# A change to a kernel

A Trainium2 kernel in raw Bass. Each change is traced through the code before it is run; then its result is given, and at the end why.

## The inputs

From the reference program:

~~~python
D_MODEL = 1024
BATCH = 1
SEQ = 1024
DEPTH = 2
DEC_BATCH = 8
DEC_SEQ = 16
PAST_LEN = 1024
CHUNK = 64
A_HEADS = 8
A_KV_HEADS = 2
A_GROUP = A_HEADS // A_KV_HEADS
HEAD_DIM = 64
A_Q = A_HEADS * HEAD_DIM
A_KV = A_KV_HEADS * HEAD_DIM
WINDOW = 128
WIN_CHUNKS = WINDOW // CHUNK
ROPE_DIM = HEAD_DIM // 4
ROPE_THETA = 500000.0
CONV_CH = D_MODEL // 2
CONV_W = 31
M_HEADS = 4
M_WIDTH = D_MODEL
M_DIM = M_WIDTH // M_HEADS
QK_CONV_W = 4
D_FF = 4 * D_MODEL
EVEN_IN = A_Q + 2 * A_KV + 2 * CONV_CH
EVEN_MIX = A_Q + CONV_CH
ODD_IN = 4 * M_WIDTH + 2 * M_HEADS
N_EVEN = (DEPTH + 1) // 2
N_ODD = DEPTH // 2
EPS = 1e-6
kernel_name = 'hybrid_streaming_swa_conformer_mlstm_step'
~~~

The reference program's inputs, by name, type and shape:

~~~text
x_prompt: float32 [1, 1024, 1024]
x_sample: float32 [8, 16, 1024]
cache_swa_k: float32 [1, 8, 128, 2, 64]
cache_swa_v: float32 [1, 8, 128, 2, 64]
state_conv: float32 [1, 8, 30, 512]
state_qk_conv: float32 [1, 8, 3, 2048]
state_mlstm_C: float32 [1, 8, 4, 256, 256]
state_mlstm_n: float32 [1, 8, 4, 256]
state_mlstm_m: float32 [1, 8, 4]
norm_mix_g: float32 [2, 1024]
norm_ffn_g: float32 [2, 1024]
norm_out_g: float32 [1024]
w_in_even: float32 [1, 1024, 1792]
attn_sink: float32 [1, 8]
conv_w: float32 [1, 31, 512]
conv_b: float32 [1, 512]
conv_ln_g: float32 [1, 512]
conv_ln_b: float32 [1, 512]
w_out_even: float32 [1, 1024, 1024]
w_in_odd: float32 [1, 1024, 4104]
qk_conv_w: float32 [1, 4, 2048]
qk_conv_b: float32 [1, 2048]
gate_b_i: float32 [1, 4]
gate_b_f: float32 [1, 4]
mlstm_norm_g: float32 [1, 1024]
w_out_odd: float32 [1, 1024, 1024]
w_ff1: float32 [2, 1024, 4096]
w_ff2: float32 [2, 4096, 1024]
~~~

## The kernel

This version passes the check below. Parts that the changes do not touch are left out, as marked.

~~~python
import concourse.bass as bass
from concourse import mybir
from contextlib import ExitStack
F32 = mybir.dt.float32
F32R = mybir.dt.float32r
ALU = mybir.AluOpType
ACT = mybir.ActivationFunctionType
AX = mybir.AxisListType.X
P = 128
D = 1024
KT = D // P
TP = 1024
NB, TB = 8, 16
T = TP + NB * TB
# ... lines 15 to 22 left out
SK = WIN + TB
# ... lines 24 to 27 left out
SLOT_IN = [2, 4, 3, 5]
# ... lines 29 to 34 left out
MD = 256
MA = MD + 1
LC = 128
NLC = TP // LC
QW = 4
QH = QW - 1
# ... lines 41 to 46 stand in the diff
U_OUT1 = U_HEAD + MH * 8
U_FF1 = U_OUT1 + 8
N_UNITS = U_FF1 + FC * 8
B_IN0, B_OUT0, B_FF0 = 0, 14, 22
B_GATE = B_FF0 + FC * 12
B_HEAD = B_GATE + 1
B_OUT1 = B_HEAD + MH * 8
B_FF1 = B_OUT1 + 8
B_END = B_FF1 + FC * 12
# ... lines 56 to 59 left out
C_LG = C_CB + CT
# ... lines 61 to 68 left out
NCOL = C_MH + MH * 16
K_ID, K_ONE, K_PERM, K_CAUS, K_BLK = range(5)
NK = 5
H_W, H_B, H_G, H_SEL = 0, 16, 20, 22
NH = H_SEL + P
NCS = 4
CS_USES = NB // NCS
SEQ = list(range(NLC - 1)) + [NLC, NLC - 1]
STREAMS = [[b] for b in range(NLC - 2)] + [[NLC - 2, NLC - 1], [], []]
# ... lines 78 to 84 stand in the diff
GATE_TO_EXP, GATE_ROWS = 20, 21
LOW = 6 * EXT + T
HIGH = (NLC + 1) * MA + 2 * QEXT + 2 * NB * P + 2 * MA + NCS * 2 * MA
def build(nc, t):
    es = ExitStack()
    with es:
        def sb(name, shape, dt=F32):
            return es.enter_context(nc.sbuf_tensor(name, shape, dt))
        def sem(name):
            return es.enter_context(nc.semaphore(name))
        cols = sb("cols", [P, NCOL])
        mats = sb("mats", [P, NK, P])
        head_par = sb("head_par", [P, NH])
        w_raw = sb("w_raw", [P, 2, D])
        w_hi = sb("w_hi", [P, 2, D], F32R)
        w_lo = sb("w_lo", [P, 2, D], F32R)
        a_hi = sb("a_hi", [P, KT, T], F32R)
        with nc.sbuf_tensor("a_lo", [P, KT, T], F32R) as a_lo:
            pass
        back = sb("back", [P, KT, T])
        low = sb("low", [P, LOW])
        rbc = sb("rbc", [P, T])
        mid = sb("mid", [P, 6784])
        with nc.sbuf_tensor("h_hi", [P, FK, T], F32R) as h_hi, nc.sbuf_tensor("h_lo", [P, FK, T], F32R) as h_lo:
            pass
        high = sb("high", [P, HIGH])
        psum = es.enter_context(nc.psum_tensor("psum", [P, 8, 512], F32))
        ident = mats[:, K_ID, :]
        ones = mats[:, K_ONE, :]
# ... lines 114 to 130 left out
        sq = take(T)
# ... lines 132 to 141 left out
        cos, sin, za, zs = take(T), take(T), take(T), take(T)
# ... lines 143 to 154 left out
        take = carve(low)
        mq, mk, mo, mv = take(2, T), take(2, T), take(2, T), take(2, T)
        ks = take(MD)
        take = carve(high)
        vaug = take(NLC + 1, MA)
        qext = take(2, QEXT)
# ... lines 161 to 167 stand in the diff
        mix = take(2, T)
        mneg = take(T)
        rows = mix[:, 0, :]
        eM = take(2, P)
        sT = take(2, P)
        tB = take(2, MA + 1)
# ... lines 174 to 180 stand in the diff
        wcb = take(MH, 16)
        wch = take(16)
        mend = take(16)
        ws8 = take(NB)
        sm = take(2, 8)
        wd = take(MH * 16)
        junk = take(MD)
        Q_INT, Q_WS, Q_G, Q_EM = range(4)
        cols_in, mats_in, cs_tab_in, cache_in, hist_in = [sem(n) for n in (
# ... lines 190 to 206 stand in the diff
                "hi", "mixed")]
        spilled, gates_act, gate_rows, g_out = sem("spilled"), sem("gates_act"), sem("gate_rows"), sem("gate_out")
        par_in, head_set, qconv, qsilu, osig, vtr, vcp = [sem("m_" + n) for n in (
            "par_in", "head_set", "conv", "silu", "ogate", "vtr", "vcopied")]
        qh_in = [sem(f"m_hist_in{i}") for i in range(4)]
        qh_out = [sem(f"m_hist_out{i}") for i in range(4)]
        es_done, e_done, st_done, intra_done, kw_done, ab_done, tb_done, num_done, c_done, cu_done, dn_done, ss_done, \
            sc_own, sc_done, hn_done, ht_done, mix_done = [sem("m_" + n) for n in (
                "scores", "decay", "gated", "intra", "kw", "numer", "inter_scaled", "num", "delta", "state", "den",
# ... lines 216 to 228 stand in the diff
        AX_R2 = AX_R1 + NT
        AX_GT = AX_R2 + NT
        AX_WC = AX_GT + 3
        AX_R3 = AX_WC + 1
        AX_R4 = AX_R3 + NT
# ... lines 234 to 265 left out
        def gain(m, k):
            return cols[:, C_G + KT * m + k:C_G + KT * m + k + 1]
# ... lines 268 to 272 left out
        def _(sp):
            def load(u, s, split):
                if split is not None:
                    sp.wait_ge(w_split, split)
                sp.dma_start(w_raw[:, s, :], t["wall"][u]).then_inc(w_in[s], 16)
# ... lines 278 to 280 left out
                for s in range(2):
                    load(2 * i + s, s, 2 * i + (s - 1))
            load(N_UNITS - 1, 0, N_UNITS - 2)
        @block.gpsimd
        def _(pool):
            def split(s, loads, units, used):
# ... lines 287 to 293 stand in the diff
                nc.gpsimd.tensor_tensor(w_lo[:, s, :], w_raw[:, s, :], w_hi[:, s, :].bitcast(F32), ALU.subtract)\
                    .then_inc(w_split, 1)
            def single(u, used):
                split(u % 2, u // 2 + 1, u + 1, used)
            def ff(u0, b0):
                before = [-1, 0] + FF_BLOCKS[:6]
                with pool.Fori(0, FC) as c:
                    for j in range(8):
                        u = u0 + j
                        split(u % 2, 4 * c + (u // 2 + 1), 8 * c + (u + 1), 12 * c + (b0 + before[j]))
            product_p = vc.rearrange("p b k -> p (b k)")
            product_s = kwm[:, 0, 0:NB * TB]
            def tap(n):
                j, r = POOL_TAPS[n]
                src, dst = ext[:, SLOT_IN[j], :], ext[:, j, :]
                sdst = sample(dst[:, TP:T], 0, TB)
                ssrc = src[:, HIST + TP:EXT].rearrange("p (b w) -> p b w", w=HIST + TB)[:, :, r:r + TB]
                w = cols[:, C_CW + CW * j + r:C_CW + CW * j + r + 1]
                if n == 0:
                    pool.wait_ge(cols_in, 16)
                    pool.wait_ge(pads, 1)
                    pool.wait_ge(hist_in, 16 * CT)
                    pool.wait_ge(ext_done, j + 1)
                    cb = cols[:, C_CB + j:C_CB + j + 1]
                    nc.gpsimd.tensor_scalar(dst[:, 0:TP], src[:, 0:TP], w, cb, ALU.mult, ALU.add)\
# ... lines 319 to 321 left out
                if n == CW:
                    pool.wait_ge(conv_done, 2 * (DVE_TAPS[3] + T3))
                m = 4 * n - 2
                parts = [(dst[:, 0:TP], src[:, r:r + TP], product_p),
# ... lines 326 to 342 left out
            pool.dma_start(vc[:, :, :], t["vcache"]).then_inc(vc_in, 16)
# ... lines 344 to 349 left out
            ff(U_FF0, B_FF0)
# ... lines 351 to 356 left out
            def head(h, last):
# ... lines 358 to 362 left out
                for p in range(NLC + 1):
                    s = p % 2
                    pool.wait_ge(ss_done, 9 * h + (p + 1))
                    nc.gpsimd.tensor_tensor(sm[:, s, 4:5], sm[:, s, 3:4], cols[:, C_POW:C_POW + 1], ALU.add)\
                        .then_inc(sc_own, 1)
                    pool.wait_ge(sc_own, 18 * h + (2 * p + 1))
                    nc.gpsimd.tensor_tensor(sm[:, s, 5:6], sm[:, s, 4:5], cols[:, C_POW + 1:C_POW + 2], ALU.pow)\
                        .then_inc(sc_own, 1)
# ... lines 371 to 376 stand in the diff
                        head_unit(p + 3)
            with pool.Fori(0, MH - 1) as h:
                head(h, False)
            head(MH - 1, True)
            with pool.Fori(0, 3) as i:
                for s in range(2):
# ... lines 383 to 388 stand in the diff
            tr = nc.tensor.transpose
            def passes(s, k, kk, b, hi, lo, first, last):
                z = 3 * (b % 2)
                n = 0
                for w, a in ((w_hi, hi), (w_hi, lo), (w_lo, hi)):
                    for i in range(NT):
                        r = mm(psum[:, z + i, 0:TN], w[:, s, k * P:(k + 1) * P], a[:, kk, tok(i)],
                               start=first and n == 0, stop=last and n == 2)
                    n += 1
                return r
            def unit(s, units, b, free, ready=None):
                pe.wait_ge(w_split, units)
                if free is not None:
                    pe.wait_ge(evicted, free)
                for k in range(KT):
                    if ready is not None:
                        ready(k)
                    r = passes(s, k, k, b, a_hi, a_lo, k == 0, k == KT - 1)
                r.then_inc(block_done, 1)
# ... lines 408 to 419 left out
            def token_sums(n, m):
                pe.wait_ge(ssq_done, KT * (m + 1))
                for i in range(NT):
                    aux(n + i, [(0, TN, (ones, ssq[:, tok(i)], True, True))])
            def split_ready(base, sums=None):
                def ready(k):
                    if sums and k == KT - 2:
                        token_sums(*sums)
                    pe.wait_ge(lo_done, base + k + 1)
                return ready
            def ff(u0, b0, base, sums):
                unit(u0 % 2, u0 + 1, b0, b0 - 1, split_ready(base, sums))
                def chunk(c):
                    for j in range(1, FK):
                        u, b = u0 + j, b0 + j
                        unit(u % 2, 8 * c + (u + 1), b, 12 * c + (b - 1))
                    for j in range(4):
                        u = u0 + FK + j
                        pe.wait_ge(w_split, 8 * c + (u + 1))
                        for o in range(2):
                            b = b0 + FK + 2 * j + o
                            pe.wait_ge(evicted, 12 * c + (b - 1))
                            for k in range(FK):
                                if j == 0 and o == 0:
                                    pe.wait_ge(h_done, FK * c + (FK * FC * (b0 > B_GATE) + k + 1 + ONE))
                                r = passes(u % 2, FK * o + k, k, b, h_hi, h_lo, k == 0, k == FK - 1)
                            r.then_inc(block_done, 1)
                with pe.Fori(0, FC - 1) as c:
                    chunk(c)
                    unit(u0 % 2, 8 * c + (u0 + 9), b0, 12 * c + (b0 + 11))
                chunk(FC - 1)
            pe.wait_ge(mats_in, 16)
            unit(0, 1, 0, None, split_ready(0))
            token_sums(AX_R0, 0)
            unit(1, 2, 1, None)
            with pe.Fori(1, 5) as i:
                for s in range(2):
                    unit(s, 2 * i + (s + 1), s, 2 * i + (s - 1))
            def rope(n, b, src):
                pe.wait_ge(evicted, b + 1)
                for i in range(NT):
                    aux(n + i, [(0, TN, (mats[:, K_PERM, :], src[:, tok(i)], True, True))])
            unit(0, 11, 10, 9)
# ... lines 463 to 469 left out
            for j in range(1, 4):
                unit((10 + j) % 2, 11 + j, 10 + j, 9 + j)
# ... lines 472 to 477 left out
            def scores(c, p):
# ... lines 479 to 481 left out
                if is_sample(c):
# ... lines 483 to 485 left out
                    pe.wait_ge(kc_done, 1)
# ... lines 487 to 496 left out
            def flip(c, p):
# ... lines 498 to 503 left out
                pe.sem_inc(pe_step, 1)
# ... lines 505 to 513 left out
            def weigh(c, p):
# ... lines 515 to 520 left out
                pe.sem_inc(pe_step, 1)
# ... lines 522 to 537 left out
            def layer_norm(n):
                if n == 2 * NCH + 1:
                    pe.wait_ge(conv_done, 2 * (DVE_TAPS[3] + T3))
                    pe.wait_ge(pool_conv, POOL_STEPS)
                    pe.wait_ge(ptb_done, 2 * NCH - 4)
                for g in {1: (0, 1), 3: (2,), 5: (3,), 6: (4,), 7: (5,)}.get(n - 2 * NCH, ()):
# ... lines 544 to 546 left out
                    if g >= NT:
                        pe.wait_ge(ln_sq, i + 1)
# ... lines 549 to 564 left out
            def normed_conv(k):
                if k == CT:
                    pe.wait_ge(ln_lo, NT)
# ... lines 568 to 582 left out
            pe.wait_ge(aux_read, AX_R3)
            def head(h, last):
# ... lines 585 to 605 left out
                def piece(m):
# ... lines 607 to 610 left out
                    if i == 0:
                        pe.wait_ge(w_split, 8 * h + (U_HEAD + j + 1))
# ... lines 613 to 616 left out
                    for k in range(KT):
                        for q, (w, a) in enumerate(((w_hi, a_hi), (w_hi, a_lo), (w_lo, a_hi))):
# ... lines 619 to 621 left out
                def scores(p):
# ... lines 623 to 627 left out
                    mm(psum[:, s, 0:P], head_par[0:MH, H_SEL:H_SEL + P], mneg[0:MH, q], start=True, stop=False)
                    mm(psum[:, s, 0:P], ident, mats[:, K_CAUS if c < NLC else K_BLK, :], start=False, stop=True)
# ... lines 630 to 643 left out
                def stream(b, c, first):
                    s = b % NCS
                    pe.wait_ge(cs_in[s], 16 * CS_USES * h + 16 * (b // NCS + 1))
                    for k in range(2):
                        r = mm(psum[:, STREAM_BANK, 0:MA], qx[:, k, b, :], csl[:, s, MA * k:MA * (k + 1)],
# ... lines 649 to 651 left out
                    pe.wait_ge(kwm_done, 8 * h + (b + 1))
                    if first:
                        pe.wait_ge(cu_done, 9 * h + (c + 2))
                    else:
                        pe.wait_ge(csu_done, 8 * h + (b + ONE))
                    for k in range(2):
                        r = mm(psum[:, 4 + k, 0:MA], kwm[:, b % 2, P * k:P * k + P], vaug[:, NLC, :],
                               start=True, stop=True)
                    r.then_inc(csc_done, 1)
# ... lines 661 to 670 left out
                pe.wait_ge(qx_done, h + 1)
                pe.wait_ge(evicted, 8 * h + (B_HEAD + 7))
                for p in range(NLC + 1):
# ... lines 674 to 679 left out
                    if c < NLC:
# ... lines 681 to 687 left out
                        if c >= 1:
                            pe.wait_ge(csu_done, 8 * h + (min(c + (c == NLC - 1), NB) + ONE))
# ... lines 690 to 699 left out
                if not last:
                    pe.wait_ge(mix_done, 9 * h + (9 + ONE))
                    pe.wait_ge(csu_done, 8 * h + (8 + ONE))
                    b = B_HEAD + 10
                    unit((U_HEAD + 2) % 2, 8 * h + (U_HEAD + 11), b, 8 * h + (b - 1))
            with pe.Fori(0, MH - 1) as h:
                head(h, False)
# ... lines 707 to 716 stand in the diff
            V = nc.vector
            for counted in [h_done, mix_done, csu_done, mix_out, cp_out] + cs_out + qh_out:
                dve.sem_inc(counted, ONE)
            def rest(m, k, n, src=None, g=None):
                dve.wait_ge(hi_done, n)
                src = x[:, k, :] if src is None else src
                V.scalar_tensor_tensor(out=a_lo[:, k, :], in0=src, scalar=1.0 if m is None else gain(m, k),
                                       in1=a_hi[:, k, :].bitcast(F32), op0=ALU.mult, op1=ALU.subtract)\
                    .then_inc(lo_done, 1)
            def add_squares(m, k):
                n = KT * m + k
                dve.wait_ge(sq_done, n + 1)
                q = (sq, hid)[k % 2]
                if k == 0:
                    V.tensor_copy(ssq[:, :], q).then_inc(ssq_done, 1)
                else:
                    dve.wait_ge(ssq_done, n)
                    V.tensor_tensor(ssq[:, :], ssq[:, :], q, ALU.add).then_inc(ssq_done, 1)
            def token_scale(n, m):
                for i in range(NT):
                    dve.wait_ge(aux_done, n + i + 1)
                    V.tensor_scalar(rbc[:, tok(i)], psum[:, 6 + (n + i) % 2, 0:TN], 1.0 / D, EPS, ALU.mult, ALU.add)\
                        .then_inc(aux_read, 1)
                dve.wait_ge(aux_read, n + NT)
                V.reciprocal(rbc[:, :], rbc[:, :]).then_inc(rsum_done, 1)
                dve.wait_ge(rbc_done, m + 1)
            def project(b, dst):
                dve.wait_ge(block_done, b + 1)
                V.tensor_tensor(by3(dst), out3(b), by3(rbc[:, :]), ALU.mult).then_inc(evicted, 1)
# ... lines 746 to 750 left out
            def ff(b0, m, last):
                hb = FK * FC * (b0 > B_GATE)
                def up(c, j):
                    dve.wait_ge(block_done, 12 * c + (b0 + j + 1))
                    dve.wait_ge(h_done, FK * c + (hb + j + ONE))
                    V.scalar_tensor_tensor(out=by3(hid), in0=out3(b0 + j), scalar=0.0, in1=by3(rbc[:, :]),
                                           op0=ALU.max, op1=ALU.mult).then_inc(evicted, 1)
                    dve.wait_ge(hsq_done, FK * c + (hb + j + 1))
                    V.tensor_tensor(h_lo[:, j, :], hid, h_hi[:, j, :].bitcast(F32), ALU.subtract).then_inc(h_done, 1)
                with dve.Fori(0, FC - 1) as c:
                    for j in range(FK):
                        up(c, j)
                    for k in range(KT):
                        residual(b0 + FK + k, 12 * c + (b0 + FK + k + 1), k)
                for j in range(FK):
                    up(FC - 1, j)
                for k in range(KT):
                    residual(b0 + FK + k, 12 * (FC - 1) + (b0 + FK + k + 1), k)
                    if not last:
                        rest(m, k, (m if m < 3 else m + 1) * KT + k + 1)
                    add_squares(m, k)
            dve.wait_ge(cols_in, 16)
            dve.wait_ge(mats_in, 16)
            for k in range(KT):
                rest(0, k, k + 1)
                add_squares(0, k)
            V.memset(ext[:, 2:CT + 2, 0:HIST], 0.0).then_inc(pads, 1)
            token_scale(AX_R0, 0)
            def glu(j):
                project(2 * j, za)
                project(2 * j + 1, zs)
                dve.wait_ge(sig_done, j + 1)
                e = ext[:, SLOT_IN[j], :]
                V.tensor_tensor(e[:, HIST:HIST + TP], za[:, 0:TP], zs[:, 0:TP], ALU.mult)
                V.tensor_tensor(sample(e[:, HIST + TP:EXT], HIST, HIST + TB), sample(za[:, TP:T], 0, TB),
                                sample(zs[:, TP:T], 0, TB), ALU.mult).then_inc(ext_done, 1)
            def conv(j, first, last):
                src, dst = ext[:, SLOT_IN[j], :], ext[:, j, :]
                sdst = sample(dst[:, TP:T], 0, TB)
                ssrc = src[:, HIST + TP:EXT].rearrange("p (b w) -> p b w", w=HIST + TB)
                n = 2 * DVE_TAPS[j]
                if first == 0:
                    w = cols[:, C_CW + CW * j:C_CW + CW * j + 1]
                    cb = cols[:, C_CB + j:C_CB + j + 1]
                    dve.wait_ge(ext_done, j + 1)
                    dve.wait_ge(pads, 1)
                    dve.wait_ge(hist_in, 16 * CT)
                    if j > 0:
                        dve.wait_ge(conv_done, n)
                        dve.wait_ge(conv_out[SLOT_IN.index(j)], 32)
                    V.tensor_scalar(dst[:, 0:TP], src[:, 0:TP], w, cb, ALU.mult, ALU.add).then_inc(conv_done, 1)
                    V.tensor_scalar(sdst, ssrc[:, :, 0:TB], w, cb, ALU.mult, ALU.add).then_inc(conv_done, 1)
                    first = 1
                with dve.Fori(first, last) as r:
                    w = cols[:, bass.ds(r + (C_CW + CW * j), 1)]
                    dve.wait_ge(conv_done, 2 * r + (n - 1))
                    V.scalar_tensor_tensor(out=dst[:, 0:TP], in0=src[:, bass.ds(r, TP)], scalar=w,
                                           in1=dst[:, 0:TP], op0=ALU.mult, op1=ALU.add).then_inc(conv_done, 1)
                    dve.wait_ge(conv_done, 2 * r + n)
                    V.scalar_tensor_tensor(out=sdst, in0=ssrc[:, :, bass.ds(r, TB)], scalar=w,
                                           in1=sdst, op0=ALU.mult, op1=ALU.add).then_inc(conv_done, 1)
            def rope(n, dst, tile):
                for i in range(NT):
# ... lines 814 to 816 left out
                    V.tensor_tensor(dst[:, tok(i)], dst[:, tok(i)], cos[:, tok(i)], ALU.mult).then_inc(rope_done, 1)
                    dve.wait_ge(aux_read, n + i + 1)
                    dve.wait_ge(rope_done, 2 * (NT * tile + i) + 1)
                    V.tensor_tensor(dst[:, tok(i)], dst[:, tok(i)], za[:, tok(i)], ALU.add).then_inc(rope_done, 1)
# ... lines 821 to 841 left out
            dve.wait_ge(rope_done, 2 * NT)
            V.tensor_copy(kc[:, :, WIN:SK], sample(kT[:, TP:T], 0, TB)).then_inc(kc_done, 1)
# ... lines 844 to 862 left out
            def variance(i):
# ... lines 864 to 868 left out
                V.reciprocal(rows_v[:, tok(i)], rows_v[:, tok(i)]).then_inc(ln_v, 1)
            def scaled(i):
                dve.wait_ge(ln_rstd, i + 1)
                V.tensor_tensor(ext[:, 0:CT, tok(i)], ext[:, 0:CT, tok(i)],
                                rows_v[:, tok(i)].unsqueeze(1).to_broadcast([P, CT, TN]), ALU.mult)\
                    .then_inc(ln_scaled, 1)
            def conv_split(i):
                dve.wait_ge(ln_y, CT * (i + 1))
                V.tensor_scalar(a_hi[:, CT:2 * CT, tok(i)], ext[:, 0:CT, tok(i)], 1.0, None, ALU.mult)\
                    .then_inc(ln_hi, 1)
                dve.wait_ge(ln_hi, i + 1)
                V.tensor_tensor(a_lo[:, CT:2 * CT, tok(i)], ext[:, 0:CT, tok(i)],
                                a_hi[:, CT:2 * CT, tok(i)].bitcast(F32), ALU.subtract).then_inc(ln_lo, 1)
# ... lines 882 to 890 left out
            def maxima(c, p):
                n = 2 * c + p
                width, col = (1, 4) if is_sample(c) else (2, 2 * p)
                if is_sample(c):
                    src = psum[:, p, 0:SK].unsqueeze(1)
                else:
                    w = CH * (c + 1) if isinstance(c, int) and c < 2 else 3 * CH
                    src = psum[:, p, 0:384].rearrange("p (v k) -> p v k", v=2)[:, :, 0:w]
# ... lines 899 to 901 left out
                V.tensor_reduce(st[:, p, 0:width], src, AX, ALU.max).then_inc(stat_done, 1)
# ... lines 903 to 956 left out
            dve.wait_ge(rope_done, 2 * NT * 5)
            V.memset(qs[:, :, :, :], 0.0).then_inc(stat_done, 1)
            V.memset(obs[:, :, :], 0.0)
            V.tensor_scalar(nsink, cols[:, C_SINK:C_SINK + 5], -1.0, None, ALU.mult).then_inc(stat_done, 1)
# ... lines 961 to 995 left out
            V.tensor_tensor(by3(gz)[0:64], gsrc[0:64], by3(rbc[:, :])[0:64], ALU.mult).then_inc(evicted, 1)
# ... lines 997 to 1049 left out
            def head(h, last):
# ... lines 1051 to 1058 left out
                dve.wait_ge(cp_out, 16 * h + ONE)
                V.memset(cst[:, :, :], 0.0).then_inc(cu_done, 1)
                def qk_ext(j):
# ... lines 1062 to 1066 left out
                    V.tensor_tensor(e[:, QH:QH + 2 * TN].rearrange("p (a b) -> p a b", a=2), z[:, 0:2, :],
                                    by3(rbc[:, :])[:, 0:2, :], ALU.mult)
                    V.tensor_tensor(e[:, QH + 2 * TN:QH + TP], z[:, 2, 0:TP - 2 * TN], rbc[:, 2 * TN:TP], ALU.mult)
                    V.tensor_tensor(sample(e[:, QH + TP:QEXT], QH, QH + TB), sample(z[:, 2, TP - 2 * TN:TN], 0, TB),
                                    sample(rbc[:, TP:T], 0, TB), ALU.mult).then_inc(evicted, 1)
# ... lines 1072 to 1076 left out
                    for r in range(QW):
                        w = head_par[:, H_W + QW * i + r:H_W + QW * i + r + 1]
                        for part, (o, a) in enumerate((
                                (dst[:, 0:TP], e[:, r:r + TP]),
                                (sample(dst[:, TP:T], 0, TB), es_[:, :, r:r + TB]))):
                            if r == 0:
                                V.tensor_scalar(o, a, w, head_par[:, H_B + i:H_B + i + 1], ALU.mult, ALU.add)\
# ... lines 1084 to 1091 left out
                for b in range(NB):
                    r = V.tensor_copy(qx[:, :, b, TB * b:TB * (b + 1)], mq[:, :, TP + TB * b:TP + TB * (b + 1)])
                r.then_inc(qx_done, 1)
                dve.wait_ge(block_done, 8 * h + (B_HEAD + 7))
                V.tensor_tensor(by3(mo[:, 0, :]), out3(B_HEAD + 6), by3(rbc[:, :]), ALU.mult).then_inc(evicted, 1)
                dve.wait_ge(mix_out, 16 * h + ONE)
                def piece(m):
                    if last and m > 2:
# ... lines 1100 to 1108 left out
                    V.tensor_tensor(dst, psum[:, PIECE_BANK, 0:TN], rbc[:, tok(i)], ALU.mult)\
                        .then_inc(piece_out if i < 2 else evicted, 1)
                def gated(p):
# ... lines 1112 to 1115 left out
                    V.scalar_tensor_tensor(out=sT[:, s, :], in0=psum[:, s, P:2 * P], scalar=MD ** -0.5,
                                           in1=eM[:, s, :], op0=ALU.mult, op1=ALU.mult).then_inc(st_done, 1)
                def numerator(p):
# ... lines 1119 to 1123 left out
                    den = num[:, s, MD:MA]
# ... lines 1125 to 1131 left out
                def normed(p):
                    s = p % 2
                    dve.wait_ge(sc_done, 9 * h + (p + 1))
                    V.tensor_scalar(hn[:, s, :], num[:, s, 0:MD], sm[:, s, 6:7], 16.0, ALU.mult, ALU.mult)\
                        .then_inc(hn_done, 1)
                def gate_out(p):
# ... lines 1138 to 1141 left out
                    for k in range(2):
                        r = V.scalar_tensor_tensor(out=mix[:, k, q], in0=psum[:, 2 + k, HT:HT + P],
                                                   scalar=head_par[:, H_G + k:H_G + k + 1], in1=mo[:, k, q],
                                                   op0=ALU.mult, op1=ALU.mult)
                    r.then_inc(mix_done, 1)
                def updated(b):
                    s = b % NCS
                    dve.wait_ge(csc_done, 8 * h + (b + 1))
                    m = csl[:, s, :].rearrange("p (k e) -> p k e", k=2)
                    V.scalar_tensor_tensor(out=m, in0=m, scalar=wch[:, 8 + b:9 + b], in1=psum[:, 4:6, 0:MA],
                                           op0=ALU.mult, op1=ALU.add).then_inc(csu_done, 1)
                gated(0)
                for p in range(NLC + 1):
                    c = SEQ[p]
                    if p < NLC:
                        gated(p + 1)
                        piece(p)
                    if c < NLC:
                        dve.wait_ge(c_done, 8 * h + (c + 1))
                        V.scalar_tensor_tensor(out=cst[:, :, :], in0=cst[:, :, :], scalar=wch[:, c:c + 1],
                                               in1=psum[:, 4:6, 0:MA], op0=ALU.mult, op1=ALU.add).then_inc(cu_done, 1)
# ... lines 1163 to 1171 stand in the diff
                piece(NLC)
                gate_out(NLC)
            with dve.Fori(0, MH - 1) as h:
# ... lines 1175 to 1192 stand in the diff
        def _(act):
            A = nc.scalar.activation
            dma = act.dma_start
            def high_part(m, k, src=None):
                src = x[:, k, :] if src is None else src
                A(a_hi[:, k, :], src, ACT.Copy, scale=1.0 if m is None else gain(m, k)).then_inc(hi_done, 1)
            def square(m, k):
                n = KT * m + k
                if n >= 2:
                    act.wait_ge(ssq_done, n - 1)
                A((sq, hid)[k % 2], x[:, k, :], ACT.Square).then_inc(sq_done, 1)
            def root(m):
                act.wait_ge(rsum_done, m + 1)
                A(rbc[:, :], rbc[:, :], ACT.Sqrt).then_inc(rbc_done, 1)
            def ff(b0, m, last):
                hb = FK * FC * (b0 > B_GATE)
                def up(c, j):
                    act.wait_ge(evicted, 12 * c + (b0 + j + 1))
                    A(h_hi[:, j, :], hid, ACT.Square)
                    A(hid, hid, ACT.Square).then_inc(hsq_done, 1)
                with act.Fori(0, FC) as c:
                    for j in range(FK):
                        up(c, j)
                for k in range(KT):
                    act.wait_ge(evicted, 12 * (FC - 1) + (b0 + FK + k + 1))
                    if not last:
                        high_part(m, k)
                    square(m, k)
                    if not last:
                        dma(t["x_spill"][k], x[:, k, :]).then_inc(spilled, 16)
            dma(cols[:, :], t["cols"]).then_inc(cols_in, 16)
            dma(mats[:, :, :], t["mats"]).then_inc(mats_in, 16)
            for k in range(KT):
                dma(x[:, k, :], t["x"][k]).then_inc(x_in[k], 16)
            dma(kc[:, :, 0:WIN], t["kcache"]).then_inc(cache_in, 16)
            act.wait_ge(cols_in, 16)
            for k in range(KT):
                act.wait_ge(x_in[k], 16)
                high_part(0, k)
                square(0, k)
            act.wait_ge(lo_done, KT)
            act.wait_ge(sq_done, KT)
            for j in range(CT):
                dma(ext[:, SLOT_IN[j], HIST + TP:EXT].rearrange("p (b w) -> p b w", w=HIST + TB)[:, :, 0:HIST],
                    t["conv_hist"][j]).then_inc(hist_in, 16)
            root(0)
            act.wait_ge(rbc_done, 1)
            dma(cos, t["cos"]).then_inc(cs_tab_in, 16)
            dma(sin, t["sin"]).then_inc(cs_tab_in, 16)
            for j in range(CT):
                act.wait_ge(evicted, 2 * j + 2)
                A(zs, zs, ACT.Sigmoid).then_inc(sig_done, 1)
                act.wait_ge(ext_done, j + 1)
                e = ext[:, SLOT_IN[j], :]
                dma(t["conv_p"][j], e[:, TP:TP + HIST]).then_inc(conv_out[j], 16)
                act.wait_ge(hist_in, 16 * CT)
                dma(t["conv_s"][j], e[:, HIST + TP:EXT].rearrange("p (b w) -> p b w", w=HIST + TB)[:, :, TB:])\
                    .then_inc(conv_out[j], 16)
            act.wait_ge(evicted, 10)
            dma(t["v_p"], vT[:, TP - WIN:TP]).then_inc(kv_out, 16)
            dma(t["v_s"], vT[:, TP:T]).then_inc(kv_out, 16)
            act.wait_ge(kc_done, 1)
            dma(t["k_p"], kT[:, TP - WIN:TP]).then_inc(kv_out, 16)
            dma(t["k_s"], kc[:, :, TB:SK]).then_inc(kv_out, 16)
            def probs(c, p):
# ... lines 1258 to 1267 left out
                for v, a, w in cells:
                    A(pr[:, p, a:a + w], psum[:, p, a:a + w], ACT.Exp, bias=st[:, p, 2 + v:3 + v], scale=ATT_SCALE,
                      accum_out=st[:, p, 6 + v:7 + v])
                col = C_SINK + (4 if is_sample(c) else 2 * p)
                for v, _, _ in cells:
                    r = A(st[:, p, 10 + v:11 + v], cols[:, col + v:col + v + 1], ACT.Exp, bias=st[:, p, 2 + v:3 + v])
                r.then_inc(p_done, 1)
            def copy_first(c, p):
# ... lines 1276 to 1279 left out
                if is_sample(c):
                    A(pT[:, p, 0, :], psum[:, 2 + 2 * p, 0:P], ACT.Copy)
                    r = A(pT[0:TB, p, 1, :], psum[0:TB, 2 + 2 * p, P:2 * P], ACT.Copy)
                else:
                    w = CH if isinstance(c, int) and c == 0 else P
                    r = A(pT[0:w, p, 0:2, :], psum[0:w, 2 + 2 * p, 0:2 * P].rearrange("p (v q) -> p v q", v=2), ACT.Copy)
                r.then_inc(pt_done, 1)
            def result_high(c, p):
                n = 2 * c + p
                act.wait_ge(ot_done, n + 1)
                act.sem_inc(act_step, 1)
# ... lines 1291 to 1293 left out
            def step(c, p):
# ... lines 1295 to 1299 left out
                if 0 <= i < NT:
# ... lines 1301 to 1306 left out
                    A(lnsq[:, :, :], ext[:, 0:CT, tok(i)], ACT.Square).then_inc(ln_sq, 1)
            attention_steps(act, step)
            for i in range(NT):
                act.wait_ge(ln_v, i + 1)
                A(zs[:, tok(i)], zs[:, tok(i)], ACT.Sqrt).then_inc(ln_rstd, 1)
            for i in range(NT):
                act.wait_ge(ln_scaled, i + 1)
                for j in range(CT):
                    A(ext[:, j, tok(i)], ext[:, j, tok(i)], ACT.Silu, bias=cols[:, C_LB + j:C_LB + j + 1],
                      scale=cols[:, C_LG + j:C_LG + j + 1]).then_inc(ln_y, 1)
            act.wait_ge(ln_lo, NT)
            act.wait_ge(kv_out, 16 * 4)
            for j in range(CT):
                act.wait_ge(conv_out[j], 32)
            for k in range(KT):
                dma(x[:, k, :], t["x"][k]).then_inc(x_in[k], 16)
# ... lines 1323 to 1335 left out
            A(gz[32:36, :], gt[32:36, :], ACT.Abs).then_inc(gact_own, 1)
            act.wait_ge(gact_own, 1)
            A(gz[32:36, :], gz[32:36, :], ACT.Exp, scale=-1.0).then_inc(gact_own, 1)
            act.wait_ge(gact_own, 2)
            A(gz[32:36, :], gz[32:36, :], ACT.Ln, bias=1.0).then_inc(gates_act, 1)
# ... lines 1341 to 1345 left out
            A(wc16[0:MH, :], wc16[0:MH, :], ACT.Exp).then_inc(gates_act, 1)
            dma(t["m_out"], mend[0:MH, :]).then_inc(g_out, 16)
            act.wait_ge(gate_rows, GATE_ROWS + 2)
            def head(h, last):
                act.wait_ge(mix_done, 9 * h + ONE)
                dma(head_par[:, :], t["head_par"][h]).then_inc(par_in, 16)
                def history(i):
                    e = qext[:, i % 2, QH + TP:QEXT].rearrange("p (b w) -> p b w", w=QH + TB)
                    dma(e[:, :, 0:QH], t["qk_hist"][h, i]).then_inc(qh_in[i], 16)
                def sample_in(b):
                    s = b % NCS
                    act.wait_ge(cs_out[s], 16 * CS_USES * h + (16 * (b // NCS) + ONE))
                    dma(csl[:, s, :], t["mem_in"][h, b]).then_inc(cs_in[s], 16)
# ... lines 1359 to 1364 left out
                def turned(n, dst):
                    act.wait_ge(vtr, 10 * h + (n + 1))
                    A(dst, psum[:, 6 + n % 2, 0:MD], ACT.Copy).then_inc(vcp, 1)
                for i in range(4):
# ... lines 1369 to 1372 left out
                    dma(t["qk_p"][h, i], e[:, TP:TP + QH]).then_inc(qh_out[i], 16)
                    dma(t["qk_s"][h, i], e[:, QH + TP:QEXT].rearrange("p (b w) -> p b w", w=QH + TB)[:, :, TB:])\
                        .then_inc(qh_out[i], 16)
                    for n in range(2 * i, 2 * i + 2 + (i == 3)):
                        turned(n, vaug[:, n, 0:MD])
# ... lines 1378 to 1381 left out
                    A(dst, dst, ACT.Silu).then_inc(qsilu, 1)
# ... lines 1383 to 1386 left out
                A(mo[:, 0, :], mo[:, 0, :], ACT.Sigmoid).then_inc(osig, 1)
                act.wait_ge(head_set, 2 * h + 2)
                def decay(p):
                    s = p % 2
                    act.wait_ge(es_done, 9 * h + (p + 1))
                    A(eM[:, s, :], psum[:, s, 0:P], ACT.Exp, bias=rth[:, SEQ[p], Q_G:Q_G + 1]).then_inc(e_done, 1)
                def keys(c):
# ... lines 1394 to 1397 left out
                    A(kw[:, s, :], psum[:, z, 2 * P:2 * P + MD], ACT.Copy, scale=rth[:, c, Q_WS:Q_WS + 1])\
                        .then_inc(kw_done, 1)
                def inter(p):
                    s, z = p % 2, 3 if SEQ[p] < NLC else STREAM_BANK
                    act.wait_ge(ab_done, 9 * h + (p + 1))
                    A(tB[:, s, 0:MA], psum[:, z, 0:MA], ACT.Copy, scale=rth[:, SEQ[p], Q_INT:Q_INT + 1])\
                        .then_inc(tb_done, 1)
                def sumsq(p):
                    s = p % 2
                    act.wait_ge(dn_done, 27 * h + (3 * p + 3))
                    A(junk, num[:, s, 0:MD], ACT.Square, scale=sm[:, s, 2:3], accum_out=sm[:, s, 3:4])\
                        .then_inc(ss_done, 1)
                def masked_keys(b):
                    if b >= 2:
                        act.wait_ge(csc_done, 8 * h + (b - 1))
                    A(kwm[:, b % 2, :], ks, ACT.Copy, scale=ws8[:, b:b + 1]).then_inc(kwm_done, 1)
                def sample_out(b):
                    s = b % NCS
                    act.wait_ge(csu_done, 8 * h + (b + 1 + ONE))
                    dma(t["mem_s"][h, b], csl[:, s, :]).then_inc(cs_out[s], 16)
                def ogate(m):
# ... lines 1419 to 1422 left out
                    A(mo[:, 1, tok(m)], mo[:, 1, tok(m)], ACT.Sigmoid).then_inc(osig, 1)
# ... lines 1424 to 1426 left out
                for p in range(NLC + 1):
# ... lines 1428 to 1440 left out
                    if p >= 2:
                        for b in STREAMS[p - 2]:
                            if b + NCS < NB:
                                sample_in(b + NCS)
                    if last and LAST_O <= p < LAST_O + MH - 1:
                        act.wait_ge(block_done, B_OUT1)
# ... lines 1447 to 1456 stand in the diff
                if not last:
                    dma(t["mix_spill"][h], mix[:, :, :]).then_inc(mix_out, 16)
            with act.Fori(0, MH - 1) as h:
                head(h, False)
            head(MH - 1, True)
            for k in range(2):
                high_part(None, KT - 2 + k, mix[:, k, :])
            for i in range(4):
                act.wait_ge(qh_out[i], 32 * MH + ONE)
            for k in range(KT):
                dma(x[:, k, :], t["x_spill"][k]).then_inc(x_in[k], 16)
            for s in range(NCS):
                act.wait_ge(cs_out[s], 16 * CS_USES * MH + ONE)
            act.wait_ge(cp_out, 16 * MH + ONE)
# ... lines 1471 to 1474 left out
            for k in range(KT):
                if k == KT - 1:
                    act.wait_ge(evicted, B_OUT1 + KT)
                high_part(3, k)
            square(3, KT - 1)
# ... lines 1480 to 1493 stand in the diff
    "qk_s": (MH, 4, P, NB, QH), "mem_p": (MH, P, 2, MA), "mem_s": (MH, NB, P, 2 * MA), "m_out": (MH, 16),
    "x_spill": (KT, P, T), "mix_spill": (MH, P, 2, T),
}
def _lay_out(i):
    import numpy as np
    def by_k(w):
# ... lines 1500 to 1522 left out
    heads = w[:, :4 * D].reshape(D, 4, MH, MD)[:, [2, 1, 0, 3]].transpose(0, 2, 1, 3).reshape(D, 4 * D)
    units += [by_k(gates), by_k(heads), by_k(i["w_out_odd"][0]), ffn(1)]
    a["wall"] = np.concatenate(units)
# ... lines 1526 to 1542 left out
    c[:, C_POW] = MD * EPS
    c[:, C_POW + 1] = -0.5
    c[0:MH, C_MH:C_MH + MH * 16] = np.repeat(np.eye(MH, dtype=np.float32), 16, axis=1)
    a["cols"] = c
# ... lines 1547 to 1557 left out
    a["mats"] = m
# ... lines 1559 to 1561 left out
    cos, sin = np.ones((P, T), np.float32), np.zeros((P, T), np.float32)
    for base in (0, 8, HD, HD + 8):
        cos[base:base + 8] = np.cos(ang)
        sin[base:base + 8] = np.sin(ang)
    a["cos"], a["sin"] = cos, sin
    a["kcache"] = i["cache_swa_k"][0].transpose(2, 3, 0, 1).reshape(P, NB, WIN)
    a["vcache"] = i["cache_swa_v"][0].transpose(1, 0, 2, 3).reshape(WIN, NB, P)
    a["conv_hist"] = i["state_conv"][0].reshape(NB, HIST, CT, P).transpose(2, 3, 0, 1)
# ... lines 1570 to 1575 left out
    a["qk_hist"] = by_head(i["state_qk_conv"][0])
# ... lines 1577 to 1582 left out
    a["head_par"] = hp
    mem = np.concatenate([i["state_mlstm_C"][0].transpose(0, 1, 3, 2), i["state_mlstm_n"][0][..., None]], axis=-1)
    a["mem_in"] = mem.reshape(NB, MH, 2, P, MA).transpose(1, 0, 3, 2, 4).reshape(MH, NB, P, 2 * MA)
# ... lines 1586 to 1626 left out
~~~

## The check

Each version is built for the chip and then run in the instruction-level simulator with its race detector on. The run must end, and the outputs must be finite and agree with the reference within bounds. A version can fail by a data race, a semaphore race, a deadlock, NaN or inf, wrong values, a read of memory that it has not written, or a refusal by the build. The simulator fills memory that was never written with NaN and refuses most reads of bytes that still belong to an earlier tile.

## Change 1, to the kernel above

~~~diff
--- before.py
+++ after.py
@@ -41,6 +41,7 @@
 QEXT = QH + TP + NB * (QH + TB)
 FC = 8
 FK = 4
+POOL_Y = 2
 U_IN0, U_OUT0, U_FF0 = 0, 14, 22
 U_GATE = U_FF0 + FC * 8
 U_HEAD = U_GATE + 1
@@ -78,7 +79,6 @@
 PIECE_BANK, STREAM_BANK = 6, 7
 PIECES = 6
 LAST_O = 2
-RELOADED = [[], [0], [1], [2], [3], [4, 5]]
 HT = 288
 ONE = 1
 NSINK = 2
@@ -161,7 +161,7 @@
         qx = take(2, NB, P)
         cst = take(2, MA)
         csl = take(NCS, 2 * MA)
-        high_end = sb("kwm", [P, 2, MD])
+        kwm = sb("kwm", [P, 2, MD])
         take = carve(high)
         gz, gt, glf, gb, gg, gd, gm, gp = [take(T) for _ in range(8)]
         take = carve(mid)
@@ -174,7 +174,6 @@
         num = take(2, MA + 1)
         kw = take(2, MD)
         hn = take(2, MD)
-        kwm = high_end
         rtc = take(NLC + 1, 4, MH)
         rth = take(NLC + 1, 4)
         wc16 = take(16)
@@ -190,17 +189,17 @@
             "cols_in", "mats_in", "cos_sin_in", "cache_in", "hist_in")]
         x_in = [sem(f"x_in{k}") for k in range(KT)]
         w_in = [sem(f"w_in{s}") for s in range(2)]
-        w_taken, w_high, w_split = sem("w_taken"), sem("w_high"), sem("w_split")
+        split_step, w_high, w_split = sem("split_step"), sem("w_high"), sem("w_split")
         block_done, evicted = sem("block_done"), sem("evicted")
-        sq_done, ssq_copy, ssq_done = sem("sq_done"), sem("ssq_copy"), sem("ssq_done")
+        sq_done, ssq_done = sem("sq_done"), sem("ssq_done")
         aux_done, aux_read, rsum_done, rbc_done = [sem(n) for n in ("aux_done", "aux_read", "rsum_done", "rbc_done")]
         hi_done, lo_done, hsq_done, h_done = [sem(n) for n in ("hi_done", "lo_done", "hsq_done", "h_done")]
-        pads, sig_done, ext_done, conv_done, rope_done, v_in_place, kc_done, kv_out = [sem(n) for n in (
-            "pads", "sig_done", "ext_done", "conv_done", "rope_done", "v_in_place", "kc_done", "kv_out")]
+        pads, sig_done, ext_done, conv_done, rope_done, kc_done, kv_out = [sem(n) for n in (
+            "pads", "sig_done", "ext_done", "conv_done", "rope_done", "kc_done", "kv_out")]
         conv_out = [sem(f"conv_state_out{j}") for j in range(CT)]
         pool_conv, ln_sum, ln_read = sem("pool_conv"), sem("ln_sum"), sem("ln_read")
-        ln_centred, ln_sq, ln_v, ln_rstd, ln_scaled, ln_y, ln_hi, ln_lo = [sem("ln_" + n) for n in (
-            "centred", "sq", "var", "rstd", "scaled", "y", "hi", "lo")]
+        ln_sq, ln_v, ln_rstd, ln_scaled, ln_y, ln_hi, ln_lo = [sem("ln_" + n) for n in (
+            "sq", "var", "rstd", "scaled", "y", "hi", "lo")]
         q_staged, s_done, stat_done, m_done, p_done, t_done, pt_done, ptb_done, pe_step, pv_done, den_done, o_done, ot_done, \
             ahi_done, mixed = [sem("att_" + n) for n in (
                 "staged", "scores", "stat", "max", "probs", "tr", "tr_copied", "tr_last_copied", "step", "pv", "den", "out", "out_tr",
@@ -216,13 +215,14 @@
                 "ss", "pow", "scale", "hn", "hT", "mix")]
         cs_in = [sem(f"m_cs_in{s}") for s in range(NCS)]
         cs_out = [sem(f"m_cs_out{s}") for s in range(NCS)]
-        qx_done, kwm_done, csc_done, csu_done, cp_out, mix_out, mix_in = [sem("m_" + n) for n in (
-            "qx", "kwm", "sample_delta", "sample_state", "prompt_out", "mix_out", "mix_in")]
+        qx_done, kwm_done, csc_done, csu_done, cp_out, mix_out = [sem("m_" + n) for n in (
+            "qx", "kwm", "sample_delta", "sample_state", "prompt_out", "mix_out")]
         gact_own = sem("gates_act_own")
         vc_in, v_old_out, act_step = sem("cached_values_in"), sem("v_old_out"), sem("act_step")
         piece_done, piece_out = sem("piece_done"), sem("piece_out")
+        back_high, back_split = sem("back_high"), sem("back_split")
         mix_back = [sem(f"mix_back{h}") for h in range(MH)]
-        y_done, y_out = sem("y_done"), sem("y_out")
+        y_done, y_pool, y_scaled, y_out = sem("y_done"), sem("y_pool"), sem("y_scaled"), sem("y_out")
         block = es.enter_context(nc.Block())
         AX_R0, AX_KROPE, AX_V, AX_QROPE = 0, 3, 6, 12
         AX_R1 = AX_QROPE + 4 * NT
@@ -287,7 +287,7 @@
                 pool.wait_ge(w_in[s], loads * 16)
                 if used is not None:
                     pool.wait_ge(block_done, used)
-                pool.sem_inc(w_taken, 1)
+                pool.sem_inc(split_step, 1)
                 nc.gpsimd.tensor_scalar(w_hi[:, s, :], w_raw[:, s, :], 1.0, 1.0, ALU.mult, ALU.mult)\
                     .then_inc(w_high, 1)
                 pool.wait_ge(w_high, units)
@@ -371,6 +371,14 @@
                     pool.wait_ge(sc_own, 18 * h + (2 * p + 2))
                     nc.gpsimd.tensor_tensor(sm[:, s, 6:7], sm[:, s, 5:6], sm[:, s, 2:3], ALU.mult)\
                         .then_inc(sc_done, 1)
+                    if last and p > LAST_O:
+                        k = p - LAST_O - 1
+                        pool.wait_ge(mix_back[k // 2], 16)
+                        nc.gpsimd.tensor_scalar(a_hi[:, k, :], back[:, k, :], 1.0, 1.0, ALU.mult, ALU.mult)\
+                            .then_inc(back_high, 1)
+                        pool.wait_ge(back_high, k + 1)
+                        nc.gpsimd.tensor_tensor(a_lo[:, k, :], back[:, k, :], a_hi[:, k, :].bitcast(F32),
+                                                ALU.subtract).then_inc(back_split, 1)
                     if p in (1, 2):
                         head_unit(p + 7)
                     if p in (7, 8) and not last:
@@ -383,6 +391,9 @@
                     u = U_OUT1 + 2 + s
                     split(u % 2, i + (u // 2 + 1), 2 * i + (u + 1), 2 * i + (B_OUT1 + s + 1))
             ff(U_FF1, B_FF1)
+            pool.wait_ge(rbc_done, 5)
+            for k in range(KT - POOL_Y, KT):
+                nc.gpsimd.tensor_tensor(x[:, k, :], x[:, k, :], rbc[:, :], ALU.mult).then_inc(y_pool, 1)
         @block.tensor
         def _(pe):
             mm = nc.tensor.matmul
@@ -707,10 +718,15 @@
             head(MH - 1, True)
             pe.wait_ge(mix_done, 9 * MH + ONE)
             pe.wait_ge(csu_done, 8 * MH + ONE)
+            def heads_split(k):
+                if k < KT - 2:
+                    pe.wait_ge(back_split, k + 1)
+                else:
+                    pe.wait_ge(lo_done, 3 * KT + (k - KT + 3))
             for j in range(8):
                 u, b = U_OUT1 + j, B_OUT1 + j
-                unit(u % 2, u + 1, b, b - 1, split_ready(3 * KT) if j == 0 else None)
-            ff(U_FF1, B_FF1, 4 * KT, (AX_R3, 3))
+                unit(u % 2, u + 1, b, b - 1, heads_split if j == 0 else None)
+            ff(U_FF1, B_FF1, 3 * KT + 2, (AX_R3, 3))
             token_sums(AX_R4, 4)
         @block.vector
         def _(dve):
@@ -1163,9 +1179,6 @@
                     numerator(p)
                     for b in STREAMS[p]:
                         updated(b)
-                    if last and p > LAST_O:
-                        for k in RELOADED[p - LAST_O - 1]:
-                            rest(None, k, 3 * KT + k + 1, src=back[:, k, :])
                     if p >= 1:
                         gate_out(p - 1)
                     normed(p)
@@ -1175,18 +1188,18 @@
                 head(h, False)
             head(MH - 1, True)
             for k in range(2):
-                rest(None, KT - 2 + k, 4 * KT - 1 + k, src=mix[:, k, :])
+                rest(None, KT - 2 + k, 3 * KT + 1 + k, src=mix[:, k, :])
             for k in range(KT):
                 residual(B_OUT1 + k, B_OUT1 + k + 1, k, 48)
                 if k < KT - 1:
                     add_squares(3, k)
             for k in range(KT):
-                rest(3, k, 4 * KT + k + 1)
+                rest(3, k, 3 * KT + 2 + k + 1)
             add_squares(3, KT - 1)
             token_scale(AX_R3, 3)
             ff(B_FF1, 4, True)
             token_scale(AX_R4, 4)
-            for k in range(KT):
+            for k in range(KT - POOL_Y):
                 V.scalar_tensor_tensor(out=x[:, k, :], in0=x[:, k, :], scalar=gain(4, k), in1=rbc[:, :],
                                        op0=ALU.mult, op1=ALU.mult).then_inc(y_done, 1)
         @block.scalar
@@ -1447,10 +1460,6 @@
                         act.wait_ge(mix_out, 16 * (MH - 1) + ONE)
                         g = p - LAST_O
                         dma(back[:, 2 * g:2 * g + 2, :], t["mix_spill"][g]).then_inc(mix_back[g], 16)
-                    if last and p > LAST_O:
-                        for k in RELOADED[p - LAST_O - 1]:
-                            act.wait_ge(mix_back[k // 2], 16)
-                            high_part(None, k, back[:, k, :])
                 act.wait_ge(cu_done, 9 * h + 9)
                 dma(t["mem_p"][h], cst[:, :, :]).then_inc(cp_out, 16)
                 act.wait_ge(mix_done, 9 * h + (9 + ONE))
@@ -1480,14 +1489,18 @@
             root(3)
             ff(B_FF1, 4, True)
             root(4)
-            for k in range(KT):
+            for k in range(KT - POOL_Y):
                 act.wait_ge(y_done, k + 1)
+                dma(t["y"][k], x[:, k, :]).then_inc(y_out, 16)
+            for i in range(POOL_Y):
+                k = KT - POOL_Y + i
+                act.wait_ge(y_pool, i + 1)
+                A(x[:, k, :], x[:, k, :], ACT.Copy, scale=gain(4, k)).then_inc(y_scaled, 1)
+                act.wait_ge(y_scaled, i + 1)
                 dma(t["y"][k], x[:, k, :]).then_inc(y_out, 16)
             act.wait_ge(y_out, 16 * KT)
             act.wait_ge(g_out, 16)
 F = "float32"
-_SHAPES_IN = ["x", "wall", "cols", "mats", "cos", "sin", "kcache", "vcache", "conv_hist", "head_par", "qk_hist",
-              "mem_in"]
 _OUTS = {
     "y": (KT, P, T), "conv_p": (CT, P, HIST), "conv_s": (CT, P, NB, HIST), "v_p": (P, WIN), "v_s": (P, NB * TB),
     "v_old": (WIN - TB, NB, P), "k_p": (P, WIN), "k_s": (P, NB, WIN), "qk_p": (MH, 4, P, QH),
~~~

### Trace

1. The hunks, in order.
 - `POOL_Y = 2` is new and `RELOADED` goes.
 - `high_end` becomes `kwm` at the same `sb("kwm", [P, 2, MD])`.
 - `w_taken` is renamed `split_step`.
 - `ssq_copy`, `v_in_place`, `ln_centred` and `mix_in` go. `back_high`, `back_split`, `y_pool` and `y_scaled` come.
 - Pool in the last head, for p > 2, writes `a_hi[:, k]` and `a_lo[:, k]` from `back[:, k]`.
 - Pool at the end multiplies x[6] and x[7] by `rbc`.
 - PE: `heads_split` replaces `split_ready(3 * KT)`, and the FF1 base becomes `3 * KT + 2`.
 - DVE: the reload `rest` goes, thresholds are renumbered, and the final loop covers 6 slices.
 - ACT: the reload `high_part` goes and a final scale of x[6], x[7] is added. `_SHAPES_IN` goes.

2. Names and unpacking. The list starting `pads` has 7 targets and 7 strings. The `ln_` list has 7 and 7, and the `m_` list 6 and 6. Four semaphores leave and four arrive, so the total stays. The only printed use of `w_taken` is renamed. No printed line uses the four removed semaphores, `high_end`, or `_SHAPES_IN`; the omitted lines cannot be checked for them. `product_s = kwm[...]` still finds `kwm`, created earlier with the same bytes.

3. Pool reload indices. With `k = p - LAST_O - 1`, p=3 gives k=0 and `mix_back[0]`. p=5 gives k=2 and `mix_back[1]`; p=8 gives k=5 and `mix_back[2]`. ACT issues g = 0, 1, 2 at p = 2, 3, 4 into `back[:, 2 * g:2 * g + 2]`, each with 16. Every k in 0..5 is covered once, each semaphore receives exactly 16, and `head(MH - 1, True)` is outside the Fori.

4. Does `back` alias anything live? `a_lo` is closed before `back` is allocated with the same size, so `back[:, k]` and `a_lo[:, k]` share bytes. Pool reads `back[:, k]` into `a_hi`, waits `back_high >= k + 1`, then computes `a_lo = back - a_hi` element by element in place. That is the same-index pattern DVE had in `rest`. The wait covers the write of `a_hi` before its read, and each Q7 core stays on its own partitions in both instructions. DMA g=2 fills slices 4 and 5 while slices 0 and 1 are being split, which is disjoint.

5. Can PE still be reading `a_hi` when Pool overwrites it? ACT runs `act.wait_ge(block_done, B_OUT1)` before each `back` DMA. B_OUT1 = 119 + 32 = 151 blocks, meaning every head block, pieces included. Pool's `mix_back` wait inherits that order, so the old readers are finished.

6. Deadlock at the Pool wait? Pool at p=3 has passed `ss_done >= 9h + 4`, so ACT has executed sumsq(3). Its exact place in ACT's loop is left out, but program order puts the g=0 DMA at p=2, ahead of a sumsq(3) made in step 3 or later. At p=5 and p=7 the needed DMAs come from ACT's steps 3 and 4, with more slack. Does ACT's `block_done` wait need a later Pool unit? `head_unit(p + 7)` runs at p=1 and 2, before any new wait, and the p = 7, 8 units are for `not last`. No cycle shows.

7. Operands. Pool `tensor_scalar` with 1.0, 1.0 into F32R and a subtract into F32R are the forms used on `w_hi` and `w_lo`. All operands are in SBUF, which GpSimd may touch.

8. Counts of `hi_done`. The passing code waited `3 * KT + k + 1` for the first reloaded slice, so 24 stands beforehand. The two `mix` slices now bring 25 and 26, and DVE waits `3 * KT + 1 + k` = 25, 26. Then `high_part(3, k)` brings 27..34 and DVE waits `3 * KT + 2 + k + 1` = 27..34. All agree.

9. Counts of `lo_done`. In `heads_split`, k=0 waits `back_split >= 1` and k=5 waits 6. k=6 waits 24 + 1 and k=7 waits 24 + 2. FF1 with base 26 waits 27..34, which `rest(3, k)` produces. Both parts of slice k are therefore complete before its matmul: `back_split` follows `back_high`, and `lo_done` follows `hi_done`. An absolute threshold in omitted ACT lines 1471-1474 could disagree; those lines are not printed.

10. Waits lost with the removed blocks. DVE lost `hi_done` waits at p = 3..8, but heads 0 to 2 run the same loop without them. `num` is protected by `normed`, which waits `sc_done`, itself behind `ss_done`. ACT lost its own `mix_back` waits. Who later overwrites those bytes? DVE `rest(3, k)` follows `residual` for all eight OUT1 blocks, whose eviction needs `block_done`. PE reached those blocks after `back_split` 6, so the DMA, Pool's reads and its writes are all behind.

11. PSUM at OUT1's start. Block 151 is odd and takes banks 3 to 5. PE still waits `mix_done >= 9 * MH + ONE` and `csu_done >= 8 * MH + ONE`. The last read of banks 4 and 5 for `cst` precedes the final `gate_out` on DVE's strict FIFO, and ACT's bank 3 read precedes `numerator` through `tb_done`. The replaced `lo_done` wait carried nothing extra here.

12. Final Pool products. `root(0)` to `root(4)` give `rbc_done` 5 at the last in-place Sqrt, so `rbc` is final. Is x[7] settled? ACT waited `evicted` before `square(4, 7)`, DVE summed it after `sq_done`, and the aux sums led to `rsum_done`, then `root(4)`. The write and read of x[6], x[7] are both behind `rbc_done` 5. DVE now touches slices 0 to 5 only and reads `rbc`; two readers do not conflict.

13. Final ACT part. DVE gives `y_done` 6 against waits 1..6. Pool gives `y_pool` 1, 2, and ACT waits i + 1 before Copy with `scale=gain(4, k)`, the form `high_part` already uses. `y_scaled` is waited before the DMA. The result is x·rbc·gain, differing only in rounding. DMAs number 6 + 2 = 8, matching `y_out >= 128`. Values finite and complete.

14. Weighing. No printed line shows a fault. The riskiest new access is Pool's write of `a_hi[:, k]` in the last head, closed by `act.wait_ge(block_done, B_OUT1)` ahead of the `mix_back` DMAs. The residual risk is in omitted lines holding removed names or old thresholds. A pass is forecast.

Verdict before the run: it passes the check (chance of passing: 88 in 100).

### Result

The version passed the check.

## Why change 1 passed

A near version failed with a semaphore race:

~~~text
SemaphoreRace: Activation (I-11300) increments semaphore 126:hi_done from 30 to 31 and is not ordered after Pool (I-1012)'s wait for it >= 30, which can be met by Pool (I-1010) (incremented it to 30) and also by this update: on hardware the wait may pass after either.
~~~

From that version to this one:

~~~diff
--- before.py
+++ after.py
@@ -221,4 +221,5 @@
         vc_in, v_old_out, act_step = sem("cached_values_in"), sem("v_old_out"), sem("act_step")
         piece_done, piece_out = sem("piece_done"), sem("piece_out")
+        back_high, back_split = sem("back_high"), sem("back_split")
         mix_back = [sem(f"mix_back{h}") for h in range(MH)]
         y_done, y_pool, y_scaled, y_out = sem("y_done"), sem("y_pool"), sem("y_scaled"), sem("y_out")
@@ -375,8 +376,8 @@
                         pool.wait_ge(mix_back[k // 2], 16)
                         nc.gpsimd.tensor_scalar(a_hi[:, k, :], back[:, k, :], 1.0, 1.0, ALU.mult, ALU.mult)\
-                            .then_inc(hi_done, 1)
-                        pool.wait_ge(hi_done, 3 * KT + k + 1)
+                            .then_inc(back_high, 1)
+                        pool.wait_ge(back_high, k + 1)
                         nc.gpsimd.tensor_tensor(a_lo[:, k, :], back[:, k, :], a_hi[:, k, :].bitcast(F32),
-                                                ALU.subtract).then_inc(lo_done, 1)
+                                                ALU.subtract).then_inc(back_split, 1)
                     if p in (1, 2):
                         head_unit(p + 7)
@@ -718,8 +719,13 @@
             pe.wait_ge(mix_done, 9 * MH + ONE)
             pe.wait_ge(csu_done, 8 * MH + ONE)
+            def heads_split(k):
+                if k < KT - 2:
+                    pe.wait_ge(back_split, k + 1)
+                else:
+                    pe.wait_ge(lo_done, 3 * KT + (k - KT + 3))
             for j in range(8):
                 u, b = U_OUT1 + j, B_OUT1 + j
-                unit(u % 2, u + 1, b, b - 1, split_ready(3 * KT) if j == 0 else None)
-            ff(U_FF1, B_FF1, 4 * KT, (AX_R3, 3))
+                unit(u % 2, u + 1, b, b - 1, heads_split if j == 0 else None)
+            ff(U_FF1, B_FF1, 3 * KT + 2, (AX_R3, 3))
             token_sums(AX_R4, 4)
         @block.vector
@@ -1183,5 +1189,5 @@
             head(MH - 1, True)
             for k in range(2):
-                rest(None, KT - 2 + k, 4 * KT - 1 + k, src=mix[:, k, :])
+                rest(None, KT - 2 + k, 3 * KT + 1 + k, src=mix[:, k, :])
             for k in range(KT):
                 residual(B_OUT1 + k, B_OUT1 + k + 1, k, 48)
@@ -1189,5 +1195,5 @@
                     add_squares(3, k)
             for k in range(KT):
-                rest(3, k, 4 * KT + k + 1)
+                rest(3, k, 3 * KT + 2 + k + 1)
             add_squares(3, KT - 1)
             token_scale(AX_R3, 3)
~~~

The weak point is Pool's wait between its two instructions on slice k, in the last head. In the near version both engines counted on `hi_done`: Pool by `.then_inc(hi_done, 1)`, Activation by `high_part`. Pool waited `hi_done >= 3 * KT + k + 1`, which is 30 for k=5. The message names exactly that wait, met by Pool's own increment to 30 or by Activation's. The Activation update is likely that of `high_part(None, KT - 2 + k, mix[:, k, :])`. No printed line orders it after Pool's k=5 wait. If it came first, the count could reach 30 before Pool's write of `a_hi[:, 5]` had finished.

Here Pool alone increments `back_high` and waits `back_high >= k + 1`, so 6 means its sixth write. `hi_done` is left to Activation: 24 before, 25 and 26 for `mix`, 27 to 34 for `high_part(3, k)`, matching the DVE waits. `lo_done` had the same sharing between Pool and DVE (likely a second race, not reported); `back_split` and `heads_split` remove it, and FF1's base falls to 26. In the kernel before the change, all printed `hi_done` increments were Activation's and all `lo_done` increments DVE's. The rule, that an increment which can also meet a wait must be ordered after that wait or after the increments it counted, is what the message reports broken.

On a chip. No chip run of this version is shown, and a pass in the simulator leaves that open.

The trace in hindsight. Steps 8 and 9 decided it: the recounted totals 25, 26, 27 to 34 and base 26 are right. They tested values only; the trace never asked whether two engines increment one semaphore, the very point on which the near version broke, and step 14 named a memory access as the riskiest place instead. Step 10 is false where it says "DVE lost `hi_done` waits at p = 3..8": `RELOADED[0]` is empty, so the six waits stood at p = 4 to 8. Step 6 rested on the unprinted place of `sumsq` in Activation's loop, and steps 2 and 9 left names and thresholds in omitted lines open; the pass settles these for the build and simulator.

To carry over. When part of a job moves to another engine, list every engine that increments each semaphore it signals, and check that no unordered increment from the other engine can meet a wait; right totals alone do not show this.
